# A change to a kernel

A Trainium2 kernel in raw Bass. Each change is traced through the code before it is run; then its result is given, and at the end why.

## The inputs

From the reference program:

~~~python
D_MODEL = 1024
BATCH = 1
SEQ = 512
DEPTH = 2
DEC_BATCH = 8
DEC_SEQ = 1
PAST_LEN = 4096
PAGE_SIZE = 128
N_EVEN = (DEPTH + 1) // 2
N_ODD = DEPTH // 2
D_POOL = D_MODEL // 2
POOL_WINDOWS = (2, 4, 8, 16)
N_POOL_GROUPS = len(POOL_WINDOWS)
POOL_GROUP_DIM = D_POOL // N_POOL_GROUPS
POOL_HIST = max(POOL_WINDOWS) - 1
D_CONV = D_MODEL // 2
CONV_WIDTH = 3
CONV_HIST = CONV_WIDTH - 1
D_IN_EVEN = D_POOL + 3 * D_CONV
D_SGU = D_MODEL
CHUNK = 128
N_SGU_HEADS = 8
SGU_HEAD_DIM = D_SGU // N_SGU_HEADS
N_GROUPS = 4
EXPERTS_PER_GROUP = 4
N_EXPERTS = N_GROUPS * EXPERTS_PER_GROUP
TOP_K = 2
D_EXPERT = 512
EPS = 1e-6
kernel_name = "hybrid_pool_conv_sgu_hmoe_step"
_drawn_inputs = setup_inputs
def setup_inputs(seed: int = 0) -> dict:
    key = jax.random.key(seed)
    ks = jax.random.split(key, 24)
    f32 = jnp.float32
    def nrm(k, shape, scale):
        return jax.random.normal(k, shape, f32) * scale
    return {
        "x_prompt": nrm(ks[0], (BATCH, SEQ, D_MODEL), 1.0),
        "x_sample": nrm(ks[1], (DEC_BATCH, DEC_SEQ, D_MODEL), 1.0),
        "state_pool": nrm(ks[2], (N_EVEN, DEC_BATCH, POOL_HIST, D_POOL), 1.0),
        "state_conv": nrm(ks[3], (N_EVEN, DEC_BATCH, CONV_HIST, D_CONV), 1.0),
        "norm_mix": 1.0 + nrm(ks[4], (DEPTH, D_MODEL), 0.05),
        "w_in_even": nrm(ks[5], (N_EVEN, D_MODEL, D_IN_EVEN), D_MODEL ** -0.5),
        "w_pool": nrm(ks[6], (N_EVEN, N_POOL_GROUPS, POOL_GROUP_DIM, POOL_GROUP_DIM), POOL_GROUP_DIM ** -0.5),
        "pool_scale": 1.0 + nrm(ks[7], (N_EVEN, D_POOL), 0.1),
        "conv_w": nrm(ks[8], (N_EVEN, CONV_WIDTH, D_CONV), CONV_WIDTH ** -0.5),
        "w_out_even": nrm(ks[9], (N_EVEN, D_POOL + D_CONV, D_MODEL), (D_POOL + D_CONV) ** -0.5),
        "w_in_odd": nrm(ks[10], (N_ODD, D_MODEL, 2 * D_SGU), D_MODEL ** -0.5),
        "sgu_norm": 1.0 + nrm(ks[11], (N_ODD, D_SGU), 0.05),
        "w_sgu": nrm(ks[12], (N_ODD, N_SGU_HEADS, CHUNK, CHUNK), CHUNK ** -0.5),
        "b_sgu": 1.0 + nrm(ks[13], (N_ODD, N_SGU_HEADS, CHUNK), 0.1),
        "w_out_odd": nrm(ks[14], (N_ODD, D_SGU, D_MODEL), D_SGU ** -0.5),
        "norm_ffn": 1.0 + nrm(ks[15], (DEPTH, D_MODEL), 0.05),
        "w_router_group": nrm(ks[16], (DEPTH, D_MODEL, N_GROUPS), D_MODEL ** -0.5),
        "b_router_group": nrm(ks[17], (DEPTH, N_GROUPS), 0.01),
        "w_router_expert": nrm(ks[18], (DEPTH, D_MODEL, N_EXPERTS), D_MODEL ** -0.5),
        "b_router_expert": nrm(ks[19], (DEPTH, N_EXPERTS), 0.01),
        "w_gate": nrm(ks[20], (DEPTH, N_EXPERTS, D_MODEL, D_EXPERT), D_MODEL ** -0.5),
        "w_up": nrm(ks[21], (DEPTH, N_EXPERTS, D_MODEL, D_EXPERT), D_MODEL ** -0.5),
        "w_down": nrm(ks[22], (DEPTH, N_EXPERTS, D_EXPERT, D_MODEL), D_EXPERT ** -0.5),
        "norm_final": 1.0 + nrm(ks[23], (D_MODEL,), 0.05),
    }
def setup_inputs(seed=0):
    import zlib
    import numpy as np
    out = dict(_drawn_inputs(seed))
    spreads = {}
    factors = {'b_router_group': 6.733, 'b_router_expert': 4.366}
    for name, (base, spread) in spreads.items():
        noise = np.random.default_rng([zlib.crc32(name.encode()), seed]).standard_normal(out[name].shape)
        drawn = base * np.exp(spread * noise) if base else spread * noise
        out[name] = __import__('jax').numpy.asarray(drawn.astype(out[name].dtype))
    for name, factor in factors.items():
        out[name] = (out[name] * factor).astype(out[name].dtype)
    return out
~~~

## The kernel

This version passes the check below. Parts that the changes do not touch are left out, as marked.

~~~python
from contextlib import ExitStack
from functools import partial
import concourse.bass as bass
from concourse import mybir
F32 = mybir.dt.float32
F32R = mybir.dt.float32r
BF16 = mybir.dt.bfloat16
I32 = mybir.dt.int32
U32 = mybir.dt.uint32
ALU = mybir.AluOpType
ACT = mybir.ActivationFunctionType
AX_X = mybir.AxisListType.X
P = 128
D = 1024
# ... lines 15 to 18 left out
NT = 5
ROWS = [P, P, P, P, NS]
KC = D // P
NG, EPG = 4, 4
NE = NG * EPG
DE = 512
FC = DE // P
# ... lines 26 to 30 left out
GATE, UP, DOWN = range(3)
MAX_OVER = 8
MAX_BLOCKS = NE + MAX_OVER
TABLE = MAX_BLOCKS + 2
BIG = -3.0e38
def need(eng, sem, count):
    if isinstance(count, int) and count <= 0:
        return
    eng.wait_ge(sem, count)
# ... lines 40 to 48 left out
def trunk(nc, x_prompt, x_sample, state_pool, state_conv, norm_mix, w_in_even, w_pool, pool_scale,
# ... lines 50 to 52 left out
    with ExitStack() as ctx:
# ... lines 54 to 67 left out
        wbuf = [[full for full, _ in pair] for pair in wpair]
        wbuf_r = [[rounded for _, rounded in pair] for pair in wpair]
# ... lines 70 to 73 left out
        ident = sb("ident", [P, P])
# ... lines 75 to 96 left out
        rs = sb("rs", [P, 5, NT])
# ... lines 98 to 116 left out
        c16 = sb("c16", [P, 5, NE])
        zero16 = sb("zero16", [P, NE])
        over = prod[:, :, :, :].rearrange("p k t e -> p (k t) e")[:, 0:MAX_OVER, :]
        over2 = sb("over2", [P, MAX_OVER, NE])
# ... lines 121 to 125 left out
        eidx = sb("eidx", [P, NE])
# ... lines 127 to 131 left out
        table = sb("table", [P, 2 * TABLE + 1], I32)
# ... lines 133 to 142 left out
        rT = arena_a[:, 0:KC * T].rearrange("p (c t) -> p c t", c=KC)
        xg = [arena_a[:, k * D:(k + 1) * D] for k in range(2)]
        xT_flat = [arena_a_r[:, k:k + D] for k in (2048, 3072)]
        xT_parts = [v.rearrange("p (c s) -> p c s", c=KC) for v in xT_flat]
        act_g = arena_a[:, 4096:4608]
# ... lines 148 to 153 stand in the diff
        hT_lo = arena_b_r[:, :].rearrange("p (c t) -> p c t", c=KC)
        hT_hi = wbuf_r[0][1][:, :].rearrange("p (c t) -> p c t", c=KC)
        pT_r = arena_a_r[:, :].rearrange("p (m t) -> p m t", m=16)
        pT_hi = [[pT_r[:, 12 + c if c < 4 else 4 + c, :] for c in range(KC)],
                 [hT_lo[:, c, :] for c in range(KC)]]
        b_bc = arena_a[:, 8 * T + 2048:8 * T + 3072].rearrange("p (h t) -> p h t", h=NH)
        xs = arena_c[:, :].rearrange("p (j d) -> p j d", j=NT)
# ... lines 161 to 169 left out
        ps = ctx.enter_context(nc.psum_tensor("ps", [P, 8, 512], F32))
# ... lines 171 to 178 left out
        ld_w = [[[sem(f"ld_w{l}{k}{p}") for p in range(2)] for k in range(3)] for l in range(2)]
# ... lines 180 to 194 left out
        wo_done, x_upd = sem("wo_done"), sem("x_upd")
# ... lines 196 to 202 left out
        moe = []
        for l in range(2):
# ... lines 205 to 211 stand in the diff
        ld_y = [sem(f"ld_y{j}") for j in range(NT)]
        y_add, results_in = sem("y_add"), sem("results_in")
# ... lines 214 to 216 left out
        quarter_buf = [wbuf[0][0], wbuf[1][0], wbuf[0][0], wbuf[1][0]]
        quarter_lo = [wbuf_r[0][0], wbuf_r[1][0], wbuf_r[0][0], wbuf_r[1][0]]
        chunk_hi = wbuf_r[1][1][:, :].rearrange("p (m c n) -> p m c n", m=4, c=KC)
        half_buf = [wbuf[2][0], wbuf[2][1]]
        half_lo = [wbuf_r[2][0], wbuf_r[2][1]]
        half_hi = [wbuf_r[0][0], wbuf_r[1][1]]
        OUT_ORDER = [[0, 4, 1, 5, 2, 6, 3, 7], list(range(KC))]
# ... lines 224 to 228 left out
        def tok(j):
            return slice(j * P, j * P + ROWS[j])
        def in_cols(w, q):
            return w[0].rearrange("(c p) n -> p c n", p=P)[:, :, q * 512:(q + 1) * 512]
        def as_kn(buf, k):
            return buf[:, 0:4096].rearrange("p (c n) -> p c n", c=k)
        def chunk_of(buf, m):
            return as_kn(buf, KC)[:, :, m * P:(m + 1) * P]
        def piece_of(buf, p):
# ... lines 238 to 246 stand in the diff
        def run_blocks(eng, l, body):
            eng.wait_ge(table_ok, l + 1)
            pairs = load_pairs(eng)
            for b in range(3):
                body(b, b % 2, b, False)
            with eng.Fori(2, pairs) as i:
                body(2 * i - 1, 1, i, False)
                body(2 * i, 0, i, False)
            body(2 * pairs - 1, 1, pairs, True)
            return pairs
        def before_same(b, par, i):
            return b // 2 if isinstance(b, int) else (i - 1 if par == 1 else i)
        def half_up(b, i):
            return (b + 1) // 2 if isinstance(b, int) else i
        def ring_slot(kind, par, g):
# ... lines 262 to 267 stand in the diff
        def small_loads(sp):
            sp.dma_start(raw_hist, state_pool[0].rearrange("b t c -> (b t) c")).then_inc(ld_hist, 16)
            sp.dma_start(raw_chist, state_conv[0].rearrange("b t c -> (b t) c")).then_inc(ld_hist, 16)
            sp.dma_start(raw_ws, w_sgu[0].rearrange("h t s -> t h s")).then_inc(ld_ws, 16)
            sp.dma_start(wpool_sb[:, :, :], w_pool[0].rearrange("g c d -> c g d")).then_inc(ld_small, 16)
            for l in range(2):
                sp.dma_start(wr[:, l, :, 0:NG], w_rg[l].rearrange("(c p) e -> p c e", p=P)).then_inc(ld_small, 16)
                sp.dma_start(wr[:, l, :, NG:], w_re[l].rearrange("(c p) e -> p c e", p=P)).then_inc(ld_small, 16)
            sp.dma_start(br[:, :, 0:NG], b_rg.partition_broadcast(P)).then_inc(ld_small, 16)
            sp.dma_start(br[:, :, NG:], b_re.partition_broadcast(P)).then_inc(ld_small, 16)
            sp.dma_start(w00[:, :], w_sgu[0, :, 0, 0:1].rearrange("h a -> (h a)").partition_broadcast(NS),
                          allow_slow_non_contiguous=True).then_inc(ld_small, 16)
        @block.sync
        def _(sp):
            xp = x_prompt[0].rearrange("(j p) d -> j p d", p=P)
            for j in range(NT):
                src = xp[j] if j < 4 else x_sample.rearrange("b s d -> (b s) d")
                sp.dma_start(x[0:ROWS[j], j, :], src).then_inc(ld_x[j], 16)
            def projections(l, w_in, w_out):
# ... lines 287 to 298 stand in the diff
                for h in range(2):
                    if l == 1:
                        sp.wait_ge(moe[0]["y_mm"], 4 * pairs - 2 + 2 * h)
                    sp.dma_start(as_kn(half_buf[h], KC),
                                 w_out[0].rearrange("(c p) n -> p c n", p=P)[:, :, h * 512:(h + 1) * 512]
                                 ).then_inc(ld_out[h], 16)
                for n in range(2, 4):
# ... lines 306 to 339 stand in the diff
            projections(1, w_in_odd, w_out_odd)
            experts_of(1)
            yp = y_prompt[0].rearrange("(j p) d -> j p d", p=P)
            for j in range(NT):
                if j < BY_POOL:
                    sp.wait_ge(fin_pool, j + 1)
                else:
                    sp.wait_ge(fin_done, j - BY_POOL + 1)
                dst = yp[j] if j < 4 else y_sample.rearrange("b s d -> (b s) d")
                sp.dma_start(dst, x[0:ROWS[j], j, :]).then_inc(fin_st, 16)
            sp.wait_ge(fin_st, 16 * NT)
            sp.wait_ge(out_st, 16 * 6)
            sp.wait_ge(state_st, 32)
        @block.gpsimd
        def _(pool):
            step = Chain(pool, const_step)
            step(pool.memset(ident[:, :], 0.0))
            step(pool.affine_select(out=ident[:, :], in_=ident[:, :], compare_op=ALU.not_equal, fill=1.0,
# ... lines 358 to 370 left out
            pool.iota(eidx[:, :], [[1, NE]], base=0, channel_multiplier=0, **flt)
# ... lines 372 to 397 left out
            for l in range(2):
                m = moe[l]
# ... lines 400 to 411 left out
                def gather_rows(b, par):
                    pool.wait_ge(m["ids"], b + 1)
                    if not isinstance(b, int):
                        pool.sem_inc(m["turn"], 1)
                    pool.indirect_dma_start(
                        out=xg[par], out_offset=None, in_=xrows[:, :],
                        in_offset=bass.IndirectOffsetOnAxis(ap=ids[:, par:par + 1], axis=0)
# ... lines 419 to 424 left out
                def body(b, par, i, last):
# ... lines 426 to 428 left out
                    if isinstance(b, int) and b == 0:
                        return
                    pool.wait_ge(m["y_out"], b)
                    pool.dma_start(yrows[bass.ds((b - 1) * P, P), :], yo[1 - par]
# ... lines 433 to 438 stand in the diff
                pool.wait_ge(m["st_y"][1], 16 * pairs)
                pool.wait_ge(m["ld_x"][0], 16 * pairs + 16)
# ... lines 441 to 443 left out
                for j in range(NT):
                    for k in range(2):
# ... lines 446 to 448 left out
                        pool.indirect_dma_start(
                            out=yg[q % 8][0:ROWS[j], :], out_offset=None, in_=yrows[:, :],
                            in_offset=bass.IndirectOffsetOnAxis(ap=slots[0:ROWS[j], k, j:j + 1],
# ... lines 452 to 457 left out
                if l == 0:
                    for j in range(NT):
                        pool.wait_ge(tile_hi, NT + j + 1)
                        pool.tensor_tensor(hT_lo[:, :, tok(j)], hT[:, :, tok(j)], hT_hi[:, :, tok(j)].bitcast(F32),
                                           ALU.subtract).then_inc(tile_lo, 1)
        @block.tensor
        def _(pe):
            def transpose_tile(ph, j, src, first_bank):
                for c in range(KC):
                    last = pe.transpose(ps[:, first_bank + c // 4, (c % 4) * P:(c % 4) * P + ROWS[j]],
                                        src[0:ROWS[j], c * P:(c + 1) * P], ident[0:ROWS[j], 0:ROWS[j]])
                return last
            def normed_tile(ph, j):
                n = NT * ph + j
                if ph % 2:
                    pe.wait_ge(x_upd, NT * (ph // 2) + j + 1)
# ... lines 474 to 479 left out
                transpose_tile(ph, j, (xs, x)[ph % 2][:, j, :], 4 + 2 * (j % 2)).then_inc(tr_done, 1)
            def split_product(out, stationary, moving, chunks=range(KC), before=None, opens=True, closes=True):
                terms = [(k, a, b) for k in chunks for a, b in ((0, 0), (0, 1), (1, 0))]
                for i, (k, a, b) in enumerate(terms):
                    if before and i % 3 == 0:
                        before(i // 3)
                    last = pe.matmul(out, stationary[a](k), moving[b](k), start=(opens and i == 0),
                                     stop=(closes and i == len(terms) - 1))
                return last
# ... lines 489 to 513 left out
            def project_out(l, ready):
                for j in range(NT):
                    ready(j)
                    pair = 2 * (j % 2)
                    need(pe, x_upd, NT * l + j - 1 if j >= 2 else 0)
                    for h in range(2):
                        last = split_product(ps[0:ROWS[j], pair + h, :],
                                             (lambda k: pT_hi[l][k][:, tok(j)], lambda k: pT_r[:, k, tok(j)]),
                                             (lambda k: as_kn(half_hi[h], KC)[:, k, :],
                                              lambda k: as_kn(half_lo[h], KC)[:, k, :]),
                                             OUT_ORDER[l], partial(chunk_ready, l, h) if j == 0 else None)
                    last.then_inc(wo_done, 1)
# ... lines 526 to 532 left out
            def router(l, j):
# ... lines 534 to 536 left out
                need(pe, lg_done, NT * l + j)
                for k in range(KC):
                    last = pe.matmul(ps[0:ROWS[j], (4, 6)[j % 2], 0:NG + NE], rT[:, k, tok(j)],
                                     wr[:, l, k, :], start=(k == 0), stop=(k == KC - 1))
                last.then_inc(lg_mm, 1)
            def ranks(l):
                pe.wait_ge(rank_in, l + 1)
                for j in range(NT):
                    for i in range(j + 1):
                        pe.matmul(ps[:, 4, j * NE:(j + 1) * NE], ones_b[:, :] if i < j else before_b[:, :],
                                  pairs_b[:, i, :], start=(i == 0), stop=(i == j), skip_group_check=True)
                for i in range(NT):
                    last = pe.matmul(ps[:, 5, 0:NE], ones_b[:, :], pairs_b[:, i, :], start=(i == 0), stop=(i == NT - 1))
                last.then_inc(rank_mm, 1)
            def experts_blocks(l):
                m = moe[l]
                def rows_T(b, par):
# ... lines 554 to 567 stand in the diff
                                      range(4 * g, 4 * g + 4), opens=(g == 0), closes=(g == 1)).then_inc(done, 1)
                def gate(b, par):
                    first_product(GATE, b, par, m["h1_mm"])
                def up(b, par):
                    first_product(UP, b, par, m["h3_mm"])
                def hidden_T(b):
# ... lines 574 to 597 stand in the diff
                    for j in range(NT):
                        last = pe.matmul(ps[:, 7, 4 * par:4 * par + 2], onehot[:, par, j, :], tok_id[:, j, :],
# ... lines 600 to 605 left out
                def body(b, par, i, last):
                    nonlocal before_x
                    first = isinstance(b, int) and b == 0
                    pe.wait_ge(m["xT_lo"], b + 1)
                    need(pe, m["silu"], b)
                    gate(b, par)
                    if not first:
                        hidden_T(b - 1)
                    if not last:
                        numbers(b + 2, par)
                    need(pe, m["hid"], b)
                    up(b, par)
                    if not last:
# ... lines 619 to 628 stand in the diff
                nv = NV if c < 4 else 5
                last = pe.transpose(ps[:, 0, c * NV:c * NV + nv], raw_vec[0:nv, c * P:(c + 1) * P],
                                    ident[0:nv, 0:nv])
            last.then_inc(vec_t, 1)
            def extra0(n):
                if n == 2:
# ... lines 635 to 637 left out
                    for g in range(4):
                        pe.transpose(ps[:, 4, g * NS * PH:(g + 1) * NS * PH], raw_hist[:, g * P:(g + 1) * P],
                                     ident[0:NS * PH, 0:NS * PH])
                    for g in range(4):
                        last = pe.transpose(ps[:, 5, g * NS * CH:(g + 1) * NS * CH],
                                            raw_chist[:, g * P:(g + 1) * P], ident[0:NS * CH, 0:NS * CH])
                    last.then_inc(vec_t, 1)
                if n == 6:
                    pe.wait_ge(ld_ws, 16)
                    for h in range(NH):
                        last = pe.transpose(ps[:, 6 + h // 4, (h % 4) * P:(h % 4 + 1) * P],
                                            raw_ws[:, h, :], ident[:, :])
                    last.then_inc(vec_t, 1)
                if n == 20:
                    pe.wait_ge(z_done, 4)
                    for g in range(4):
                        last = pe.transpose(ps[0:CH + NS, 4, g * P:(g + 1) * P],
                                            pT[:, 12 + g, SEQ - CH:T], ident[:, :])
                    last.then_inc(ost_t, 1)
                if n in POOL_AFTER:
# ... lines 658 to 664 left out
                    need(pe, ya_done, g - 1)
# ... lines 666 to 713 left out
        def _(act):
# ... lines 715 to 719 left out
            def root(ph, j, src):
                n = NT * ph + j
                r = slice(0, ROWS[j])
                act.activation(junk[r, :], src, ACT.Square, accum_out=ss[r, ph, j:j + 1]).then_inc(sq_done, 1)
# ... lines 724 to 735 left out
            def hi_tile(l, j):
                ph = 2 * l
                act.wait_ge(ev_d, NT * ph + j + 1)
                act.wait_ge(ev_a, NT * ph + j + 1)
                act.copy(hT_hi[:, :, tok(j)], hT[:, :, tok(j)]).then_inc(tile_hi, 1)
            def hi_chunk(l, c):
                q, m = c // 4, c % 4
                act.wait_ge(ld_in[q], 16 * (l + 1))
                act.copy(chunk_hi[:, m, :, :], chunk_of(quarter_buf[q], m)).then_inc(w_hi, 1)
            def hi_piece(l, h, p):
                act.wait_ge(ld_out[h], 16 * (l + 1))
                act.copy(piece_of(half_hi[h], p), piece_of(half_buf[h], p)).then_inc(wo_hi[h], 1)
# ... lines 748 to 754 left out
            def convolved_hi(g):
                act.wait_ge(yb_done, g + 1)
                act.copy(pT_hi[0][4 + g], pT[:, 4 + g, :]).then_inc(p_hi, 1)
            def take_projection(l, func):
                for n, (q, m, part) in enumerate(PRODUCTS):
# ... lines 760 to 770 left out
                    if l == 0 and n == 22:
                        act.wait_ge(ost_t, 1)
                        act.copy(ost_z, ps[0:CH + NS, 4, :]).then_inc(ost_e, 1)
                    if l == 0 and n == 26:
                        act.wait_ge(ost_t, 2)
                        act.copy(ost_u, ps[0:PH + NS, 5, :]).then_inc(ost_e, 1)
# ... lines 777 to 786 left out
            def v_square(j):
                r = slice(0, ROWS[j])
                act.wait_ge(v_cp, j + 1)
                need(act, v_sq, j)
                act.activation(junk[r, :], xs[r, j, :], ACT.Square, accum_out=ss[r, 4, j:j + 1]).then_inc(v_sq, 1)
            def exponentials(l):
                act.wait_ge(ex_in, l + 1)
                act.activation(ex[:, :, :], ex[:, :, :], ACT.Exp).then_inc(ex_out, 1)
            def experts_blocks(l):
                m = moe[l]
# ... lines 797 to 828 stand in the diff
                    hi_up(0, 0, 1, g)
                def body(b, par, i, last):
                    first = isinstance(b, int) and b == 0
# ... lines 832 to 834 left out
                    act.wait_ge(m["h1_mm"], 2 * b + 2)
                    need(act, m["hid"], b)
                    act.activation(act_g, ps[:, 0, :], ACT.Silu).then_inc(m["silu"], 1)
                    if not first:
                        hidden_hi(b - 1)
                        hi_down(b - 1, 1 - par, n, 1)
                    if not last:
                        hi_gate(b + 1, 1 - par, n + 1, 0)
# ... lines 843 to 857 stand in the diff
            act.wait_ge(consts, 1)
            fetch_root_table()
# ... lines 860 to 868 left out
            for l in range(2):
# ... lines 870 to 877 left out
                else:
                    for n, (c0, c1, j) in enumerate(MIXED):
                        act.wait_ge(mix_done, n + 1)
                        act.copy(hT_lo[:, c0:c1, tok(j)], pT[:, c0:c1, tok(j)]).then_inc(p_hi, 1)
                    act.wait_ge(vn_done, NT)
                    act.dma_start(v_p[0, 0], xs[:, 3, :]).then_inc(out_st, 16)
                    act.dma_start(v_s[0].rearrange("b s d -> (b s) d"), xs[0:NS, 4, :]).then_inc(out_st, 16)
                ph = 2 * l + 1
                fetch_root_table()
                for j in range(NT):
                    act.wait_ge(x_upd, NT * l + j + 1)
                    root(ph, j, x[0:ROWS[j], j, :])
# ... lines 890 to 896 stand in the diff
                    for c in range(4):
                        hi_chunk(1, c)
# ... lines 899 to 907 left out
            for j in range(NT):
                r = slice(0, ROWS[j])
# ... lines 910 to 914 left out
                if 1 <= j <= BY_POOL:
                    act.wait_ge(fin_rs, j)
                    act.activation(x[:, j - 1, :], x[:, j - 1, :], ACT.Copy, scale=rs[:, 4, j - 1:j]
                                   ).then_inc(fin_scaled, 1)
        @block.vector
        def _(dve):
            step = Chain(dve, dve_step)
            def scale_rows(ph, j):
                n = NT * ph + j
                r = slice(0, ROWS[j])
                dve.wait_ge(rt_done, n + 1)
                dve.reciprocal(rs[r, ph, j:j + 1], rt[r, ph, j:j + 1]).then_inc(rc_done, 1)
                dve.wait_ge(rc_done, n + 1)
                if ph % 2 == 0:
                    dve.tensor_scalar(xs[r, j, :], x[r, j, :], rs[r, ph, j:j + 1], None, ALU.mult
# ... lines 930 to 938 stand in the diff
                return vecT[:, 0:4, row:row + 1].to_broadcast([P, 4, n])
            def evacuate(ph, j, dst):
                n = NT * ph + j
                row = (0, 2, 1, 3)[ph]
                dve.wait_ge(tr_done, n + 1)
                src = ps[:, 4 + 2 * (j % 2), :].rearrange("p (c t) -> p c t", c=4)[:, :, 0:ROWS[j]]
                dve.tensor_tensor(dst[:, 0:4, tok(j)], src, gain(row, ROWS[j]), ALU.mult).then_inc(ev_d, 1)
            def bc(ap, shape):
                return ap.to_broadcast(shape)
            def first_best(src, top, onehot):
                s = [P, 5 * NT, 4]
                step(dve.tensor_reduce(top, src, AX_X, ALU.max))
                step(dve.tensor_tensor(eq[:, :, :], src, bc(top.unsqueeze(2), s), ALU.is_equal))
# ... lines 952 to 954 left out
            def one_hot(l, b, par, e=None):
                m = moe[l]
                need(dve, m["id_mm"], b - 1)
# ... lines 958 to 960 left out
                else:
                    first = table_f[:, bass.ds(TABLE + b, 1)]
                dve.scalar_tensor_tensor(out=onehot[:, par, :, :], in0=bc(rank1[:, :, bass.ds(e, 1)], s),
                                         scalar=first, in1=bc(count1[:, :].unsqueeze(1), s),
                                         op0=ALU.subtract, op1=ALU.is_equal).then_inc(m["onehot"], 1)
            def token_numbers(l, b, par):
                m = moe[l]
                dve.wait_ge(m["id_mm"], b + 1)
                need(dve, m["xT_mm"], b - 1)
# ... lines 970 to 972 left out
                dve.tensor_copy(ids[:, par:par + 1], ids_f[:, par:par + 1]).then_inc(m["ids"], 1)
            def rows_T(l, b):
# ... lines 975 to 980 stand in the diff
                first_best(lg[:, :, :].rearrange("p t (a j) -> p (t a) j", j=4), best[:, 0, :], flat[0])
                step.aside(dve.tensor_tensor(goh[:, :, :], oh[:, 0, :, 0, :],
# ... lines 983 to 1000 left out
                cnt = ps[:, 5, 0:NE]
                rank = ps[:, 4, 0:NT * NE].rearrange("p (t e) -> p t e", t=NT)
                sE = [P, NT, NE]
                s2 = [P, 2, NT, NE]
                step(dve.scalar_tensor_tensor(out=rank1[:, :, :], in0=rank, scalar=1.0, in1=pairs_b[:, :, :],
                                              op0=ALU.add, op1=ALU.mult))
                th = over[:, 0:4, :].rearrange("p a e -> p (a e)").rearrange("p (e a) -> p e a", e=NE)
                step(dve.tensor_tensor(th, bc(cnt.unsqueeze(2), [P, NE, 4]),
                                       bc(thr[:, :].unsqueeze(1), [P, NE, 4]), ALU.is_gt))
                one_hot(l, 0, 0)
                one_hot(l, 1, 1)
# ... lines 1012 to 1017 stand in the diff
                sO = [P, MAX_OVER, NE]
                jb = bc(jidx[:, :].unsqueeze(2), sO)
# ... lines 1020 to 1023 left out
                step(dve.tensor_reduce(table_f[:, NE:NE + MAX_OVER], over2[:, :, :], AX_X, ALU.add))
# ... lines 1025 to 1030 left out
                step(dve.tensor_scalar(table_f[:, TABLE + NE:TABLE + MAX_BLOCKS], o8[:, 3, :], float(P), None,
                                       ALU.mult))
                step(dve.tensor_tensor(o8[:, 0, 0:4], bc(ocs[:, NE - 1:NE], [P, 4]), thr2[:, :], ALU.is_gt))
                step(dve.tensor_reduce(table_f[:, 2 * TABLE:], o8[:, 0, 0:4], AX_X, ALU.add))
# ... lines 1035 to 1040 stand in the diff
                yr = rows[:, :, :]
                step(dve.tensor_scalar(yr, rank1[:, :, :], float(P), None, ALU.is_le))
                step(dve.tensor_tensor(yr, yr, bc(dlt.unsqueeze(1), sE), ALU.mult))
# ... lines 1044 to 1055 left out
                step(dve.tensor_scalar(both, e2, 1.0, None, ALU.add))
                step(dve.reciprocal(share, both))
                step(dve.tensor_tensor(gates[:, 0, :], top, share, ALU.mult))
# ... lines 1059 to 1078 stand in the diff
                        one_hot(l, b + 3, 1 - par, e)
                    dve.wait_ge(m["silu"], b + 1)
                    dve.wait_ge(m["h3_mm"], 2 * b + 2)
# ... lines 1082 to 1100 stand in the diff
                for k in range(2):
                    n = 2 * NT * l + 2 * j + k
# ... lines 1103 to 1107 left out
            def add_projection(l, j):
                r = slice(0, ROWS[j])
                dve.wait_ge(wo_done, NT * l + j + 1)
                dve.tensor_tensor(x[r, j, :], x[r, j, :], bank2(2 * (j % 2))[r, :], ALU.add).then_inc(x_upd, 1)
            def logits(l, j):
                r = slice(0, ROWS[j])
                dve.wait_ge(lg_mm, NT * l + j + 1)
                dve.scalar_tensor_tensor(out=lg[r, j, :], in0=ps[r, (4, 6)[j % 2], 0:NG + NE],
                                         scalar=rs[r, 2 * l + 1, j:j + 1], in1=br[r, l, :],
                                         op0=ALU.mult, op1=ALU.add).then_inc(lg_done, 1)
            def after_projection(l):
                ph = 2 * l + 1
                for j in range(NT):
                    add_projection(l, j)
                    if j >= 1:
                        evacuate(ph, j - 1, rT)
                    if j >= 2:
                        logits(l, j - 2)
                    if j == NT - 1:
                        evacuate(ph, j, rT)
                    scale_rows(ph, j)
# ... lines 1129 to 1132 left out
            def low(value_r, value, hi, done):
                dve.tensor_tensor(value_r, value, hi.bitcast(F32), ALU.subtract).then_inc(done, 1)
            def lo_tile(l, j):
                dve.wait_ge(tile_hi, NT * l + j + 1)
                low(hT_lo[:, :, tok(j)], hT[:, :, tok(j)], hT_hi[:, :, tok(j)], tile_lo)
# ... lines 1138 to 1248 left out
            for j in range(NT):
# ... lines 1250 to 1252 left out
                dve.tensor_copy(xs[r, j, :], bank2(4 + 2 * (j % 2))[r, :]).then_inc(v_cp, 1)
# ... lines 1254 to 1294 left out
            def finish(j):
                r = slice(0, ROWS[j])
                dve.wait_ge(v_rt, 1 + j + 1)
                if j < BY_POOL:
                    dve.reciprocal(rs[r, 4, j:j + 1], rt[r, 4, j:j + 1]).then_inc(fin_rs, 1)
# ... lines 1300 to 1330 left out
~~~

## The check

Each version is built for the chip and then run in the instruction-level simulator with its race detector on. The run must end, and the outputs must be finite and agree with the reference within bounds. A version can fail by a data race, a semaphore race, a deadlock, NaN or inf, wrong values, a read of memory that it has not written, or a refusal by the build. The simulator fills memory that was never written with NaN and refuses most reads of bytes that still belong to an earlier tile.

## Change 1, to the kernel above

~~~diff
--- before.py
+++ after.py
@@ -148,6 +148,8 @@
         hid = arena_a[:, 4608:5120]
         hidT_flat = [arena_a_r[:, k:k + DE] for k in (5120, 5632)]
         hidT_parts = [v.rearrange("p (c s) -> p c s", c=FC) for v in hidT_flat]
+        hidT_last_flat = [v[:, 0:DE] for v in xT_flat]
+        hidT_last = [v.rearrange("p (c s) -> p c s", c=FC) for v in hidT_last_flat]
         yg = [arena_a[:, k * D:(k + 1) * D] for k in range(8)]
         hT = arena_b[:, :].rearrange("p (c t) -> p c t", c=KC)
         yo = [arena_b[:, k * D:(k + 1) * D] for k in range(2)]
@@ -205,7 +207,7 @@
             moe.append({k: sem(f"m{l}_{k}") for k in (
                 "onehot", "id_mm", "ids_f", "ids", "xT_mm", "xT_hi", "xT_lo", "h1_mm", "silu", "h3_mm", "hid", "hT_mm", "hT_hi", "hT_lo",
                 "gate_hi", "gate_lo", "up_hi", "up_lo", "down_hi", "down_lo",
-                "y_mm", "y_out")})
+                "y_mm", "y_out", "y_last")})
             moe[l]["turn"] = sem(f"m{l}_turn")
             moe[l]["ld_x"] = [sem(f"m{l}_ld_x{p}") for p in range(2)]
             moe[l]["st_y"] = [sem(f"m{l}_st_y{p}") for p in range(2)]
@@ -238,9 +240,7 @@
             return as_kn(buf, KC)[:, 2 * p:2 * p + 2, :]
         def after_products(c):
             return 2 * c - 4
-        def expert_view(w, l):
-            return w[l].rearrange("e (c p) n -> e p c n", p=P)
-        experts = [[expert_view(w, l) for w in (w_gate, w_up, w_down)] for l in range(2)]
+        experts = [[w[l].rearrange("e (p c) n -> e p c n", p=P) for w in (w_gate, w_up, w_down)] for l in range(2)]
         def load_pairs(eng):
             return NE // 2 + eng.value_load(table[0:1, 2 * TABLE:2 * TABLE + 1], min_val=0,
                                             max_val=MAX_OVER // 2)
@@ -262,6 +262,8 @@
             return ring[(g if par == 1 else 2 + g) if kind == GATE else
                         (2 + g if par == 1 else g) if kind == UP else
                         (g if par == 1 else 2 + g)]
+        ebuf = [wbuf[GATE][::-1], wbuf[UP], wbuf[DOWN]]
+        ebuf_r = [wbuf_r[GATE][::-1], wbuf_r[UP], wbuf_r[DOWN]]
         def group_of(buf, g):
             return buf[:, g * GROUP:(g + 1) * GROUP]
         block = ctx.enter_context(nc.Block())
@@ -287,12 +289,15 @@
                 def quarter(n):
                     sp.dma_start(as_kn(quarter_buf[n], KC), in_cols(w_in, QUARTERS[l][n])
                                  ).then_inc(ld_in[n], 16)
-                for n in range(2):
-                    if l == 1:
-                        sp.wait_ge(moe[0][("h1_mm", "h3_mm")[n]], 4 * pairs - 2)
-                    quarter(n)
-                    if l == 0 and n == 0:
-                        small_loads(sp)
+                if l == 0:
+                    quarter(0)
+                    small_loads(sp)
+                    quarter(1)
+                else:
+                    sp.wait_ge(moe[0]["h1_mm"], 4 * pairs)
+                    quarter(0)
+                    sp.wait_ge(moe[0]["h3_mm"], 4 * pairs - 2)
+                    quarter(1)
                 if l == 1:
                     for j in range(NT):
                         sp.wait_ge(ld_y[j], 32)
@@ -306,34 +311,47 @@
                     sp.wait_ge(mm_done, 32 * l + 8 * (n - 1))
                     quarter(n)
             def load_weights(l, k, par, src):
-                sp.dma_start(as_kn(wbuf[k][par], KC if k < 2 else FC), src).then_inc(ld_w[l][k][par], 16)
+                sp.dma_start(as_kn(ebuf[k][par], KC if k < 2 else FC), src).then_inc(ld_w[l][k][par], 16)
             def experts_of(l):
                 m = moe[l]
                 sp.wait_ge(mm_done, 32 * (l + 1))
-                load_weights(l, 1, 0, experts[l][1][0])
-                load_weights(l, 0, 1, experts[l][0][1])
+                load_weights(l, GATE, 0, experts[l][GATE][0])
+                load_weights(l, UP, 0, experts[l][UP][0])
                 def store_tokens(j):
                     sp.wait_ge(xs_done, NT * (2 * l + 1) + j + 1)
                     sp.dma_start(xrows[j * P:j * P + ROWS[j], :], xs[0:ROWS[j], j, :]).then_inc(xs_st, 16)
                 for j in range(NT - 1):
                     store_tokens(j)
                 sp.wait_ge(wo_done, NT * (l + 1))
-                load_weights(l, 0, 0, experts[l][0][0])
+                load_weights(l, GATE, 1, experts[l][GATE][1])
                 store_tokens(NT - 1)
-                load_weights(l, 2, 0, experts[l][2][0])
+                load_weights(l, DOWN, 0, experts[l][DOWN][0])
                 sp.wait_ge(m["ld_x"][1], 16)
-                load_weights(l, 1, 1, experts[l][1][1])
-                load_weights(l, 2, 1, experts[l][2][1])
+                load_weights(l, UP, 1, experts[l][UP][1])
+                load_weights(l, DOWN, 1, experts[l][DOWN][1])
                 sp.wait_ge(table_ok, l + 1)
                 pairs = load_pairs(sp)
-                with sp.Fori(1, pairs) as i:
-                    for par in range(2):
-                        b = 2 * i + par
-                        e = sp.value_load(table[0:1, bass.ds(b, 1)], min_val=0, max_val=NE - 1)
-                        for k, used in enumerate(("h1_mm", "h3_mm", "y_mm")):
-                            sp.wait_ge(m[used], 2 * b - 2)
-                            load_weights(l, k, par, experts[l][k][bass.ds(e, 1)].rearrange(
-                                "a p c n -> (a p) c n"))
+                def expert_of(b):
+                    return sp.value_load(table[0:1, bass.ds(b, 1)], min_val=0, max_val=NE - 1)
+                def weights_of(k, e):
+                    return experts[l][k][bass.ds(e, 1)].rearrange("a p c n -> (a p) c n")
+                def next_weights(b, par):
+                    e, before = expert_of(b), expert_of(b - 1)
+                    sp.wait_ge(m["h1_mm"], 2 * b - 2)
+                    load_weights(l, GATE, par, weights_of(GATE, e))
+                    sp.wait_ge(m["h3_mm"], 2 * b - 2)
+                    load_weights(l, UP, par, weights_of(UP, e))
+                    if not (isinstance(b, int) and b == 2):
+                        sp.wait_ge(m["y_mm"], 2 * b - 4)
+                        load_weights(l, DOWN, 1 - par, weights_of(DOWN, before))
+                next_weights(2, 0)
+                with sp.Fori(2, pairs) as i:
+                    next_weights(2 * i - 1, 1)
+                    next_weights(2 * i, 0)
+                next_weights(2 * pairs - 1, 1)
+                e = expert_of(2 * pairs - 1)
+                sp.wait_ge(m["y_mm"], 4 * pairs - 4)
+                load_weights(l, DOWN, 1, weights_of(DOWN, e))
                 return pairs
             projections(0, w_in_even, w_out_even)
             pairs = experts_of(0)
@@ -433,6 +451,7 @@
                                    ).then_inc(m["st_y"][1 - par], 16)
                 pairs = run_blocks(pool, l, body)
                 pool.wait_ge(m["y_out"], 2 * pairs)
+                pool.wait_ge(m["y_last"], 1)
                 pool.dma_start(yrows[bass.ds((2 * pairs - 1) * P, P), :], yo[1]
                                ).then_inc(m["st_y"][1], 16)
                 pool.wait_ge(m["st_y"][0], 16 * pairs)
@@ -554,14 +573,14 @@
                     pe.wait_ge(m["ld_x"][par], 16 * (before_x + 1))
                     for c in range(KC):
                         last = pe.transpose(ps[:, 5 + c // 4, (c % 4) * P:(c % 4 + 1) * P],
-                                            xg[par][:, c * P:(c + 1) * P], ident[:, :])
+                                            xg[par].rearrange("s (p c) -> s c p", c=KC)[:, c, :], ident[:, :])
                     last.then_inc(m["xT_mm"], 1)
                 def first_product(kind, b, par, done):
                     lo = m["gate_lo" if kind == GATE else "up_lo"]
                     for g in range(2):
                         pe.wait_ge(lo, 2 * b + g + 1)
                         parts = [v.rearrange("p (c n) -> p c n", c=4)
-                                 for v in (ring_slot(kind, par, g), group_of(wbuf_r[kind][par], g))]
+                                 for v in (ring_slot(kind, par, g), group_of(ebuf_r[kind][par], g))]
                         split_product(ps[:, kind, :],
                                       (lambda k: xT_parts[0][:, k, :], lambda k: xT_parts[1][:, k, :]),
                                       (lambda k: parts[0][:, k - 4 * g, :], lambda k: parts[1][:, k - 4 * g, :]),
@@ -574,24 +593,33 @@
                     need(pe, m["hid"], b + 1)
                     need(pe, m["hT_lo"], b)
                     for c in range(FC):
-                        last = pe.transpose(ps[:, 4, c * P:(c + 1) * P], hid[:, c * P:(c + 1) * P], ident[:, :])
+                        last = pe.transpose(ps[:, 4, c * P:(c + 1) * P],
+                                            hid.rearrange("s (p c) -> s c p", c=FC)[:, c, :], ident[:, :])
                     last.then_inc(m["hT_mm"], 1)
-                def down(b, par):
+                def down_group(b, par, g, hid_T, bank):
+                    need(pe, m["down_lo"], 2 * b + g + 1)
+                    parts = [v.rearrange("p (c n) -> p c n", c=2)
+                             for v in (ring_slot(DOWN, 1 - par, g), group_of(ebuf_r[DOWN][par], g))]
+                    for k in (2 * g, 2 * g + 1):
+                        for h in range(2):
+                            cols = slice(h * 512, (h + 1) * 512)
+                            last = split_product(
+                                ps[:, bank + h, :],
+                                (lambda k: hid_T[0][:, k, :], lambda k: hid_T[1][:, k, :]),
+                                (lambda k: parts[0][:, k - 2 * g, cols], lambda k: parts[1][:, k - 2 * g, cols]),
+                                range(k, k + 1), opens=(k == 0), closes=(k == FC - 1))
+                    last.then_inc(m["y_mm"], 1)
+                def down(b, par, between=None):
                     need(pe, m["hT_lo"], b + 1)
                     need(pe, m["y_out"], b)
+                    down_group(b, par, 0, hidT_parts, 2)
+                    if between:
+                        between()
+                    down_group(b, par, 1, hidT_parts, 2)
+                def down_last(b):
+                    pe.wait_ge(m["hT_lo"], b + 1)
                     for g in range(2):
-                        need(pe, m["down_lo"], 2 * b + g + 1)
-                        parts = [v.rearrange("p (c n) -> p c n", c=2)
-                                 for v in (ring_slot(DOWN, 1 - par, g), group_of(wbuf_r[DOWN][par], g))]
-                        for k in (2 * g, 2 * g + 1):
-                            for h in range(2):
-                                cols = slice(h * 512, (h + 1) * 512)
-                                last = split_product(
-                                    ps[:, 2 + h, :],
-                                    (lambda k: hidT_parts[0][:, k, :], lambda k: hidT_parts[1][:, k, :]),
-                                    (lambda k: parts[0][:, k - 2 * g, cols], lambda k: parts[1][:, k - 2 * g, cols]),
-                                    range(k, k + 1), opens=(k == 0), closes=(k == FC - 1))
-                        last.then_inc(m["y_mm"], 1)
+                        down_group(b, 1, g, hidT_last, 0)
                 def numbers(b, par):
                     pe.wait_ge(m["onehot"], b + 1)
                     need(pe, m["ids_f"], b)
@@ -619,10 +647,9 @@
                         before_x = (b + 1) // 2 if isinstance(b, int) else i
                         rows_T(b + 1, 1 - par)
                     if not first:
-                        down(b - 1, 1 - par)
+                        down(b - 1, 1 - par, partial(hidden_T, b) if last else None)
                 pairs = run_blocks(pe, l, body)
-                hidden_T(2 * pairs - 1)
-                down(2 * pairs - 1, 1)
+                down_last(2 * pairs - 1)
             pe.wait_ge(consts, 1)
             pe.wait_ge(ld_vec, 16 * 5)
             for c in range(KC):
@@ -797,32 +824,41 @@
                 def rows_T(b):
                     need(act, m["xT_mm"], b + 1)
                     act.copy(xT_flat[0], bank2(5)).then_inc(m["xT_hi"], 1)
-                def hidden_hi(b):
+                def hidden_hi(b, last=False):
                     act.wait_ge(m["hT_mm"], b + 1)
-                    need(act, m["y_mm"], 2 * b)
-                    act.copy(hidT_flat[0], ps[:, 4, :]).then_inc(m["hT_hi"], 1)
+                    if last:
+                        act.wait_ge(m["h3_mm"], 2 * b + 2)
+                    else:
+                        need(act, m["y_mm"], 2 * b)
+                    act.copy((hidT_last_flat if last else hidT_flat)[0], ps[:, 4, :]).then_inc(m["hT_hi"], 1)
                 def result(b, par, stored):
                     act.wait_ge(m["y_mm"], 2 * b + 2)
                     need(act, m["st_y"][par], 16 * stored)
                     act.copy(yo[par], bank2(2)).then_inc(m["y_out"], 1)
+                def last_result(b, stored):
+                    act.wait_ge(m["y_mm"], 2 * b + 2)
+                    act.wait_ge(m["st_y"][1], 16 * stored)
+                    act.copy(yo[1][:, 0:512], ps[:, 0, :]).then_inc(m["y_out"], 1)
                 def hi_gate(b, par, n, g):
                     act.wait_ge(ld_w[l][GATE][par], 16 * n)
                     need(act, m["h3_mm"], 2 * b - 1 + g)
-                    act.copy(ring_slot(GATE, par, g), group_of(wbuf[GATE][par], g)).then_inc(m["gate_hi"], 1)
+                    act.copy(ring_slot(GATE, par, g), group_of(ebuf[GATE][par], g)).then_inc(m["gate_hi"], 1)
                 def hi_up(b, par, n, g):
                     act.wait_ge(ld_w[l][UP][par], 16 * n)
                     need(act, m["y_mm"], 2 * b - 3 + g)
-                    act.copy(ring_slot(UP, par, g), group_of(wbuf[UP][par], g)).then_inc(m["up_hi"], 1)
+                    act.copy(ring_slot(UP, par, g), group_of(ebuf[UP][par], g)).then_inc(m["up_hi"], 1)
                 def hi_down(b, par, n, g):
                     act.wait_ge(ld_w[l][DOWN][par], 16 * n)
                     act.wait_ge(m["h1_mm"], 2 * b + 3 + g)
-                    act.copy(ring_slot(DOWN, 1 - par, g), group_of(wbuf[DOWN][par], g)).then_inc(m["down_hi"], 1)
-                def hi_down_last(b, g):
-                    act.wait_ge(ld_w[l][DOWN][1], 16 * pairs)
-                    act.wait_ge(m["h1_mm"], 2 * b + 2)
-                    act.copy(ring_slot(DOWN, 0, g), group_of(wbuf[DOWN][1], g)).then_inc(m["down_hi"], 1)
+                    act.copy(ring_slot(DOWN, 1 - par, g), group_of(ebuf[DOWN][par], g)).then_inc(m["down_hi"], 1)
+                def hi_down_last(b, n, g):
+                    act.wait_ge(ld_w[l][DOWN][1], 16 * n)
+                    act.wait_ge(m["h3_mm"], 2 * b + 1 + g)
+                    act.copy(ring_slot(DOWN, 0, g), group_of(ebuf[DOWN][1], g)).then_inc(m["down_hi"], 1)
+                act.wait_ge(wo_done, NT * (l + 1))
                 for g in range(2):
                     hi_gate(0, 0, 1, g)
+                exponentials(l)
                 act.wait_ge(xs_st, 16 * NT * (l + 1))
                 rows_T(0)
                 for g in range(2):
@@ -843,15 +879,16 @@
                         hi_gate(b + 1, 1 - par, n + 1, 1)
                         rows_T(b + 1)
                         hi_up(b + 1, 1 - par, n + 1, 0)
+                    if last:
+                        for g in range(2):
+                            hi_down_last(b, n, g)
+                        hidden_hi(b, last=True)
                     if not first:
                         result(b - 1, 1 - par, (b - 1) // 2 if isinstance(b, int) else i - 1)
                     if not last:
                         hi_up(b + 1, 1 - par, n + 1, 1)
                 pairs = run_blocks(act, l, body)
-                for g in range(2):
-                    hi_down_last(2 * pairs - 1, g)
-                hidden_hi(2 * pairs - 1)
-                result(2 * pairs - 1, 1, pairs - 1)
+                last_result(2 * pairs - 1, pairs - 1)
             tables = Chain(act, table_in)
             def fetch_root_table():
                 tables(act.activation(root_eps[:, :], eps[:, :], ACT.Sqrt))
@@ -890,7 +927,6 @@
                     if j >= 1:
                         evacuate(ph, j - 1, rT)
                 evacuate(ph, NT - 1, rT)
-                exponentials(l)
                 experts_blocks(l)
                 if l == 0:
                     fetch_root_table()
@@ -930,9 +966,7 @@
                                       ).then_inc(xs_done, 1)
                     return
                 dve.wait_ge(ld_gffn, 16 * (ph // 2 + 1))
-                dve.scalar_tensor_tensor(out=xs[r, j, :],
-                                         in0=x[r, j, :],
-                                         scalar=rs[r, ph, j:j + 1],
+                dve.scalar_tensor_tensor(out=xs[r, j, :], in0=x[r, j, :], scalar=rs[r, ph, j:j + 1],
                                          in1=g_ffn[r, :],
                                          op0=ALU.mult, op1=ALU.mult).then_inc(xs_done, 1)
             def gain(row, n):
@@ -975,6 +1009,12 @@
                 m = moe[l]
                 dve.wait_ge(m["xT_hi"], b + 1)
                 low(xT_flat[1], bank2(5), xT_flat[0], m["xT_lo"])
+            def lo_group(l, kind, b, par, g):
+                m = moe[l]
+                hi, lo = (("gate_hi", "gate_lo"), ("up_hi", "up_lo"), ("down_hi", "down_lo"))[kind]
+                dve.wait_ge(m[hi], 2 * b + g + 1)
+                low(group_of(ebuf_r[kind][par], g), group_of(ebuf[kind][par], g),
+                    ring_slot(kind, 1 - par if kind == DOWN else par, g), m[lo])
             def route(l):
                 s16 = [P, NT, NG, EPG]
                 flat = [oh[:, k, :, :, :].rearrange("p t a j -> p (t a) j") for k in range(2)]
@@ -1012,6 +1052,7 @@
                 token_numbers(l, 0, 0)
                 token_numbers(l, 1, 1)
                 one_hot(l, 2, 0)
+                lo_group(l, GATE, 0, 0, 0)
                 step(dve.tensor_reduce(ov, th, AX_X, ALU.add))
                 step(dve.tensor_tensor_scan(ocs, ov, zero16[:, :], 0.0, ALU.add, ALU.add))
                 step(dve.tensor_tensor(oex, ocs, ov, ALU.subtract))
@@ -1035,6 +1076,9 @@
                 step(dve.tensor_copy(table_f[:, 0:NE], eidx[:, :]))
                 dve.tensor_copy(table[:, :], table_f[:, :]).then_inc(table_ok, 1)
                 rows_T(l, 0)
+                lo_group(l, GATE, 0, 0, 1)
+                for g in range(2):
+                    lo_group(l, UP, 0, 0, g)
                 step(dve.tensor_scalar(big, oex, float(NE - 1), float(P), ALU.add, ALU.mult))
                 step(dve.scalar_tensor_tensor(out=dlt, in0=eidx[:, :], scalar=float(P), in1=big,
                                               op0=ALU.mult, op1=ALU.subtract))
@@ -1059,20 +1103,19 @@
                 step(dve.tensor_tensor(gates[:, 1, :], gates[:, 0, :], e2, ALU.mult))
             def experts_blocks(l):
                 m = moe[l]
-                def hidden_lo(b):
+                def hidden_lo(b, parts=hidT_flat):
                     dve.wait_ge(m["hT_hi"], b + 1)
-                    low(hidT_flat[1], ps[:, 4, :], hidT_flat[0], m["hT_lo"])
-                def lo_group(kind, b, par, g):
-                    hi, lo = (("gate_hi", "gate_lo"), ("up_hi", "up_lo"), ("down_hi", "down_lo"))[kind]
-                    dve.wait_ge(m[hi], 2 * b + g + 1)
-                    low(group_of(wbuf_r[kind][par], g), group_of(wbuf[kind][par], g),
-                        ring_slot(kind, 1 - par if kind == DOWN else par, g), m[lo])
+                    low(parts[1], ps[:, 4, :], parts[0], m["hT_lo"])
+                def last_result(b, stored):
+                    dve.wait_ge(m["y_mm"], 2 * b + 2)
+                    dve.wait_ge(m["st_y"][1], 16 * stored)
+                    dve.tensor_copy(yo[1][:, 512:1024], ps[:, 1, :]).then_inc(m["y_last"], 1)
                 def body(b, par, i, last):
                     first = isinstance(b, int) and b == 0
                     if not first:
-                        lo_group(DOWN, b - 1, 1 - par, 0)
+                        lo_group(l, DOWN, b - 1, 1 - par, 0)
                         hidden_lo(b - 1)
-                        lo_group(DOWN, b - 1, 1 - par, 1)
+                        lo_group(l, DOWN, b - 1, 1 - par, 1)
                     if not last:
                         token_numbers(l, b + 2, par)
                         e = dve.value_load(table[0:1, bass.ds(b + 3, 1)], min_val=0, max_val=NE - 1)
@@ -1082,19 +1125,16 @@
                     need(dve, m["hT_mm"], b)
                     dve.tensor_tensor(hid, act_g, ps[:, 1, :], ALU.mult).then_inc(m["hid"], 1)
                     if not last:
-                        lo_group(GATE, b + 1, 1 - par, 0)
+                        lo_group(l, GATE, b + 1, 1 - par, 0)
                         rows_T(l, b + 1)
-                        lo_group(GATE, b + 1, 1 - par, 1)
-                        lo_group(UP, b + 1, 1 - par, 0)
-                        lo_group(UP, b + 1, 1 - par, 1)
-                for g in range(2):
-                    lo_group(GATE, 0, 0, g)
-                for g in range(2):
-                    lo_group(UP, 0, 0, g)
+                        lo_group(l, GATE, b + 1, 1 - par, 1)
+                        lo_group(l, UP, b + 1, 1 - par, 0)
+                        lo_group(l, UP, b + 1, 1 - par, 1)
                 pairs = run_blocks(dve, l, body)
-                for g in range(2):
-                    lo_group(DOWN, 2 * pairs - 1, 1, g)
-                hidden_lo(2 * pairs - 1)
+                lo_group(l, DOWN, 2 * pairs - 1, 1, 0)
+                hidden_lo(2 * pairs - 1, hidT_last_flat)
+                lo_group(l, DOWN, 2 * pairs - 1, 1, 1)
+                last_result(2 * pairs - 1, pairs - 1)
             def combine(l, j):
                 r = slice(0, ROWS[j])
                 dve.wait_ge(ld_y[j], 32 * (l + 1))
~~~

### Trace

1. Hunks in order.
   - `hidT_last_flat` and `hidT_last` name the first 512 columns of each `xT_flat` (arena_a 2048..2560 and 3072..3584).
   - Semaphore `y_last` is added per layer.
   - `experts` views become `(p c)`; `ebuf` and `ebuf_r` swap the two gate buffers.
   - SP: the waits before layer 1's first two quarters, the first expert loads, and `next_weights`, with DOWN one block behind.
   - Pool: an extra wait on `y_last`.
   - PE: strided transposes, `down_group`, `between`, `down_last` on banks 0 and 1.
   - ACT: `exponentials` after `hi_gate(0)`, a `wo_done` wait, the last block's tail inside the last body, `last_result`.
   - DVE: the first `lo_group` calls move into `route`; a new tail and `last_result`. One call is only reformatted.

2. Does the new contraction order agree on both sides? Weight partition p, chunk c is now row p*8+c for gate and up. `xg[par].rearrange("s (p c) -> s c p", c=KC)[:, c, :]` puts column p*8+c on partition p of chunk c. For down, FC = 4: the weight row is p*4+c, and `hid.rearrange("s (p c) -> s c p", c=FC)` gives column p*4+c. Both sums are permuted alike. The router keeps `rT` and `wr` in `(c p)`, both untouched. The transposed operand still takes its partitions from dim 0 and steps 8 or 4 elements within the row, which is the form the Trainium skill's SBUF page allows.

3. Are the swapped gate buffers free at their first loads? Gate 0 goes to `wbuf[0][1]`, which held `hT_hi`; its load follows `sp.wait_ge(mm_done, 32 * (l + 1))`. Gate 1 goes to `wbuf[0][0]`, which holds `half_hi[0]`; its load follows `wo_done`. UP 0 (`wbuf[1][0]`) held a quarter and follows `mm_done`. DOWN 0 (`half_lo[0]`), UP 1 (`half_hi[1]`) and DOWN 1 all follow `wo_done`.
   At the layer change, quarter 0 overwrites `wbuf[0][0]`, now used by odd blocks, the last included: `h1_mm >= 4 * pairs` is every gate group. Quarter 1 overwrites `wbuf[1][0]`, last used by block 2*pairs-2: `h3_mm >= 4*pairs-2` covers it. These agree with the swap.

4. Do the steady loads overwrite weights in use? Each product increments twice per block.
   - `next_weights(2, 0)`: h1_mm and h3_mm at 2, block 0 finished; DOWN skipped because 0 and 1 are preloaded.
   - b=3: waits at 4, block 1 finished; DOWN 2 into parity 0 at y_mm 2, block 0 finished.
   - b=4: waits at 6; DOWN 3 into parity 1 at y_mm 4, block 1 finished.
   - End, with pairs=8: b=15 loads DOWN 14 at y_mm 26, which is blocks 0..12; then DOWN 15 at y_mm 28, blocks 0..13.
   Every parity's previous consumer is complete, and there are `pairs` loads per parity. With `run_blocks` passing i=pairs to the last body, `half_up` gives pairs there. The line that sets ACT's `n` is left out, but `hi_down(b - 1, 1 - par, n, 1)` and `hi_gate(b + 1, ..., n + 1, 0)` are right only with that value, so `hi_down_last` waits for 16*pairs, the last DOWN load.

5. Can the lag of DOWN stall SP? GATE b is wanted by ACT in body b-1, and before it SP waits for DOWN b-2 at y_mm 2b-6. That is `down(b-4)`, run in body b-3. GATE's own wait is `gate(b-2)`. Both lie earlier on PE, so no cycle forms.

6. Can the move of `exponentials` and of the first `lo_group` deadlock? DVE's new `lo_group(l, GATE, 0, 0, 0)` waits for gate_hi 1. ACT produces that before `exponentials`, needing only `wo_done` and gate 0's load. ACT has already passed `x_upd` for all tiles, which follows `wo_done`; the load follows `mm_done`. Next, `rows_T(l, 0)` on DVE waits for xT_hi, behind ACT's `ex_in` wait. That order held before the change too: ACT already ran `exponentials` ahead of `rows_T(0)`, so `ex_in` must be raised earlier on DVE. The UP `lo_group` calls need `hi_up(0)`, which ACT reaches after xs_st and `rows_T(0)`, with no later DVE result required.

7. Does the earlier `hi_gate(0)` overwrite live data in the ring? It writes `ring[2]` and `ring[3]`. The ring's definition is left out. Formerly `ex_in` also stood before this copy; now `act.wait_ge(wo_done, NT * (l + 1))` does. That wait covers PE's last reads of pT in arena_a and of layer 1's `hT_lo` in arena_b. The `xs_st` wait stands only before `hi_up(0)`, on `ring[0]` and `ring[1]`, and formerly stood after `hi_gate(0)` too. No printed line names a reader of those slots after `wo_done`; this stays the one unseen part.

8. Last body, b=15 (pairs=8), traced by engine.
   - PE: gate(15), hidden_T(14), up(15), down group 0 of 14, hidden_T(15), down group 1 of 14, then down_last.
   - `hidden_T(15)` needs hid 16. DVE makes it from silu 16, h3_mm 32 and hT_mm 15, all issued before `between()`.
   - It also needs hT_lo 15, which frees bank 4. Banks 2 and 3 are open then, but the transposes write bank 4, so no accumulation is cleared.
   - ACT: Silu, `hidden_hi(14)`, `hi_down(14)` group 1, then `hi_down_last`. The latter needs h3_mm 31 and 32 and the DOWN 15 load, which needs y_mm 28 from body 14. Then `hidden_hi(15, last=True)` and `result(14)`.
   - DVE: after hid, DOWN 15 group 0, `hidden_lo`, group 1, `last_result`.
   No engine waits for something behind its own next instruction.

9. Is the ring free for `hi_down_last`? It writes `ring_slot(DOWN, 0, g)` = ring[2+g], used just before by UP of parity 1, also ring[2+g]. `act.wait_ge(m["h3_mm"], 2 * b + 1 + g)` is exactly the end of that UP group. Block 14's down still reads ring[0] and ring[1]. Disjoint.

10. Does `hidT_last` clobber xT? The last readers of xT are gate(15) and up(15). `hidden_hi` waits for h3_mm 32 before the high half, and DVE writes the low half after `hT_hi` 16. `down_last` waits for hT_lo 16 and down_lo 31 and 32. Pool's later gathers into `yg`, which cover these columns, follow the stores and so all the products.

11. Are banks 0 and 1 free for `down_last`? Silu reads bank 0 and hid reads bank 1; hid 16 leads to hT_mm 16, hT_hi 16, hT_lo 16. So both readers have ended. Afterward ACT reads bank 0 and DVE bank 1, while `result(14)` reads 2 and 3: different banks, so the collision in the Trainium skill's PSUM page does not arise. Each accumulation opens at k=0 and has a bank to itself. In the next layer PE waits for tiles that depend on DVE's combine, behind the y store and hence both copies.

12. Is `yo[1]` complete and free? Both writers wait for st_y[1] at 16*(pairs-1), the stores of odd blocks 1 to 13. Pool waits for y_out 16 and y_last 1 before storing. y_last is separate per layer and gets one increment.

13. Weighing: the riskiest access is `hidT_last` over xT, with banks 0 and 1 reused. It closes with `act.wait_ge(m["h3_mm"], 2 * b + 2)` and the hT_lo wait in `down_last`. What remains is a possible race on the ring slots, whose layout is not printed. The forecast is that it passes.

Verdict before the run: it passes the check (chance of passing: 86 in 100).

### Result

The version passed the check. It also gave the right result on a Trainium2 chip.

## Why change 1 passed

A near version failed with a semaphore race:

~~~text
SemaphoreRace: DVE (I-7091) increments semaphore 207:m0_y_out from 16 to 17 and is not ordered after Pool (I-7860)'s wait for it >= 15, which can be met by Activation (I-5748) (incremented it to 15) and also by this update: on hardware the wait may pass after either.
~~~

From that version to this one (the hunks that bear on the fault; 2 others are left out):

~~~diff
--- before.py
+++ after.py
@@ -208,5 +208,5 @@
                 "onehot", "id_mm", "ids_f", "ids", "xT_mm", "xT_hi", "xT_lo", "h1_mm", "silu", "h3_mm", "hid", "hT_mm", "hT_hi", "hT_lo",
                 "gate_hi", "gate_lo", "up_hi", "up_lo", "down_hi", "down_lo",
-                "y_mm", "y_out")})
+                "y_mm", "y_out", "y_last")})
             moe[l]["turn"] = sem(f"m{l}_turn")
             moe[l]["ld_x"] = [sem(f"m{l}_ld_x{p}") for p in range(2)]
@@ -449,5 +451,6 @@
                                    ).then_inc(m["st_y"][1 - par], 16)
                 pairs = run_blocks(pool, l, body)
-                pool.wait_ge(m["y_out"], 2 * pairs + 1)
+                pool.wait_ge(m["y_out"], 2 * pairs)
+                pool.wait_ge(m["y_last"], 1)
                 pool.dma_start(yrows[bass.ds((2 * pairs - 1) * P, P), :], yo[1]
                                ).then_inc(m["st_y"][1], 16)
@@ -1107,5 +1110,5 @@
                     dve.wait_ge(m["y_mm"], 2 * b + 2)
                     dve.wait_ge(m["st_y"][1], 16 * stored)
-                    dve.tensor_copy(yo[1][:, 512:1024], ps[:, 1, :]).then_inc(m["y_out"], 1)
+                    dve.tensor_copy(yo[1][:, 512:1024], ps[:, 1, :]).then_inc(m["y_last"], 1)
                 def body(b, par, i, last):
                     first = isinstance(b, int) and b == 0
~~~

The halves of the last block's result are copied by two engines: ACT's `last_result` takes bank 0, DVE's takes bank 1, and Pool must wait for both before storing `yo[1]`. The easy break is the count Pool waits on. ACT raises `y_out` in block order, and Pool's body waits `pool.wait_ge(m["y_out"], b)`, so in a 16-block run the wait for 15 must mean ACT's `result(14)`.

The near version let DVE raise `y_out` too. DVE's copy waits only for `y_mm` and `16 * stored` on `st_y[1]`: the stores of odd blocks 1 to 13. None of these follows Pool's wait for 15 or ACT's increment to 15, so DVE's update could help meet it. The message names that pair: Pool (I-7860) waiting for 15, DVE (I-7091) raising 16 to 17, with Activation (I-5748) the intended setter. A store of block 14 could then start before `yo[0]` is written.

The passing version ends DVE's copy with `.then_inc(m["y_last"], 1)`, and Pool waits `y_out` at `2 * pairs` and then `pool.wait_ge(m["y_last"], 1)`. Each semaphore has one incrementing engine, and each layer has its own pair. The deciding rule is that an increment able to meet another engine's earlier wait that is meant to pass without it must be ordered after that wait or after the increments that the wait counts.

The trace in hindsight. The forecast was right. Step 12 comes nearest the deciding point: it lists "y_out 16 and y_last 1" and one increment of `y_last`, and recounts correctly to 16 for 8 pairs. It treats the pair as completeness of `yo[1]` only; it never asks whether DVE's increment could have met Pool's body wait for 15, and step 13 names other accesses as riskiest. Step 7 left the ring's layout open as unprinted; the pass answers that for the simulated run. Steps 4 and 6 infer ACT's `n` and the place of `ex_in` from left-out lines, and step 11 leans on partly printed combine waits; the pass fits all three.

To carry over. When a copy is split between two engines, list every wait on the semaphore the new half would raise, loop-body waits included; if, for any wait that is meant to pass without it, its increment is ordered neither after that wait nor after the increments that the wait counts, give that half its own semaphore.
